# A change to a kernel

A Trainium2 kernel in raw Bass. Each change is traced through the code before it is run; then its result is given, and at the end why.

## The inputs

From the reference program:

~~~python
D_MODEL = 2048
BATCH = 1
SEQ = 256
DEPTH = 1
CHUNK = 64
Q_BLOCK = 128
ROPE_THETA = 10000.0
EPS = 1e-6
NEG = -1e30
A_HEADS = 8
A_QK_DIM = 64
A_V_DIM = 2 * A_QK_DIM
A_WIDTH = A_HEADS * A_V_DIM
B_HEADS = 16
B_KV_HEADS = 4
B_HEAD_DIM = 64
B_WIDTH = B_HEADS * B_HEAD_DIM
B_KV_WIDTH = B_KV_HEADS * B_HEAD_DIM
WINDOW = 128
WINDOW_CHUNKS = WINDOW // CHUNK
D_FF = 5632
CONV_WIDTH = 3
IN_SIZES = (A_HEADS * 2 * A_QK_DIM, A_HEADS * 2 * A_QK_DIM, A_WIDTH,
            B_WIDTH, B_KV_WIDTH, B_KV_WIDTH, D_MODEL, D_MODEL)
IN_WIDTH = sum(IN_SIZES)
N_MOD = 6
kernel_name = "hybrid_diffattn_swa_convffn_block"
_drawn_inputs = setup_inputs
def setup_inputs(seed: int = 0) -> dict:
    key = jax.random.key(seed)
    ks = jax.random.split(key, 24)
    L, D = DEPTH, D_MODEL
    f32 = jnp.float32
    def nrm(k, shape, s):
        return jax.random.normal(k, shape, f32) * s
    return {
        "x": nrm(ks[0], (BATCH, SEQ, D), 1.0),
        "c": nrm(ks[1], (BATCH, D), 1.0),
        "w_mod": nrm(ks[2], (L, D, N_MOD * D), 0.5 * D ** -0.5),
        "b_mod": nrm(ks[3], (L, N_MOD * D), 0.01),
        "g_pre_mix": 1.0 + nrm(ks[4], (L, D), 0.05),
        "g_post_mix": 1.0 + nrm(ks[5], (L, D), 0.05),
        "w_in": nrm(ks[6], (L, D, IN_WIDTH), D ** -0.5),
        "lambda_q1": nrm(ks[7], (L, A_QK_DIM), 0.1),
        "lambda_k1": nrm(ks[8], (L, A_QK_DIM), 0.1),
        "lambda_q2": nrm(ks[9], (L, A_QK_DIM), 0.1),
        "lambda_k2": nrm(ks[10], (L, A_QK_DIM), 0.1),
        "g_subln": 1.0 + nrm(ks[11], (L, A_V_DIM), 0.05),
        "w_proj_a": nrm(ks[12], (L, A_WIDTH, D), A_WIDTH ** -0.5),
        "w_proj_b": nrm(ks[13], (L, B_WIDTH, D), B_WIDTH ** -0.5),
        "sinks": nrm(ks[14], (L, B_HEADS), 0.5),
        "w_o": nrm(ks[15], (L, D, D), D ** -0.5),
        "g_pre_ffn": 1.0 + nrm(ks[16], (L, D), 0.05),
        "g_post_ffn": 1.0 + nrm(ks[17], (L, D), 0.05),
        "w_up": nrm(ks[18], (L, D, 2 * D_FF), D ** -0.5),
        "conv_w": nrm(ks[19], (L, CONV_WIDTH, 2 * D_FF), CONV_WIDTH ** -0.5),
        "conv_b": nrm(ks[20], (L, 2 * D_FF), 0.01),
        "w_down": nrm(ks[21], (L, D_FF, D), D_FF ** -0.5),
    }
def setup_inputs(seed=0):
    import zlib
    import numpy as np
    out = dict(_drawn_inputs(seed))
    spreads = {}
    factors = {'b_mod': 3.306,
     'g_pre_mix': 3.949,
     'g_post_mix': 3.579,
     'lambda_q1': 46.32,
     'lambda_k1': 64.0,
     'lambda_q2': 32.69,
     'lambda_k2': 50.164,
     'g_subln': 3.69,
     'sinks': 64.0,
     'g_pre_ffn': 2.965,
     'g_post_ffn': 4.076,
     'conv_b': 8.0}
    for name, (base, spread) in spreads.items():
        noise = np.random.default_rng([zlib.crc32(name.encode()), seed]).standard_normal(out[name].shape)
        drawn = base * np.exp(spread * noise) if base else spread * noise
        out[name] = __import__('jax').numpy.asarray(drawn.astype(out[name].dtype))
    for name, factor in factors.items():
        out[name] = (out[name] * factor).astype(out[name].dtype)
    return out
~~~

## The kernel

This version passes the check below. Parts that the changes do not touch are left out, as marked.

~~~python
from contextlib import ExitStack
import numpy as np
import concourse.bass as bass
from concourse import mybir
from concourse.bass import ds
ALU = mybir.AluOpType
ACT = mybir.ActivationFunctionType
AX = mybir.AxisListType
F32 = mybir.dt.float32
F32R = mybir.dt.float32r
BF16 = mybir.dt.bfloat16
P = 128
D = 2048
S = 256
NT = S // P
KD = D // P
CHUNK = 64
A_HEADS, A_V_DIM = 8, 128
B_HEADS, B_KV_HEADS, HEAD_DIM = 16, 4, 64
QA, KA, VA, QB, KB, VB, GA, GB = 0, 1024, 2048, 3072, 4096, 4352, 4608, 6656
D_FF = 5632
KF = D_FF // P
N_MOD = 6
EPS = 1e-6
NEG = -1e30
LAMBDA_INIT = 0.8 - 0.6
# ... lines 27 to 32 stand in the diff
W_K2048, W_K1024, W_DOWN = 8, 4, KF // 2
MU = 256
WITH_MOD = "WWMWWMWWMWWM"
PLAIN = "WWWWWWWW"
CREDIT = RAW
ONE = 1
E_AT, PT_AT, STAGE_AT = 0, 1536, 2688
Y_AT, YF_AT = 768, 1536
# ... lines 41 to 44 left out
class Tally:
    def __init__(self, sem):
        self.sem, self.k, self.step = sem, 0, None
# ... lines 48 to 52 left out
    def enter(self, i, per):
        self.step, self.start = (i, per), self.k
    def leave(self, times):
        assert self.k - self.start == self.step[1], (self.k - self.start, self.step[1])
        self.k = self.start + self.step[1] * times
        self.step = None
def build(nc, x, c, w_mod, b_mod, g_pre_mix, g_post_mix, w_in, lq1, lk1, lq2, lk2, g_subln,
          w_proj_a, w_proj_b, sinks, w_o, g_pre_ffn, g_post_ffn, w_up, conv_w, conv_b, w_down,
          identity_in, cos_in, sin_in, mask_q_in, mask_k_in, out):
    with ExitStack() as ctx:
        def sb(name, shape, dt=F32):
            return ctx.enter_context(nc.sbuf_tensor(name, shape, dt))
        def sem(name):
            return ctx.enter_context(nc.semaphore(name))
        raw = sb("raw", [P, RAW, 1024])
        w_hi = sb("w_hi", [P, HL, 2, 512], F32R)
        w_lo = sb("w_lo", [P, HL, 2, 512], F32R)
        xt = sb("xt", [P, KD, S])
        h_at = (nc.sbuf_base + 31) // 32 * 32
        h_hl = sb("h_hl", [P, KD, 2 * S], F32R)
# ... lines 73 to 96 left out
        rot = at("rot", 0, [P, 26, S])
        sig = at("sig", 0, [P, 2 * KD, S])
        q_raw = at("q_raw", 32 * KB1, [P, 26, S])
# ... lines 100 to 103 left out
        qk = at("qk", 74 * KB1, [P, 26, S])
# ... lines 105 to 109 left out
        psum = ctx.enter_context(nc.psum_tensor("psum", [P, 8, 512], F32))
        def scr(off, *shape):
            n = int(np.prod(shape))
            v = scratch[:, off:off + n]
            if len(shape) == 2:
                v = v.rearrange("p (a b) -> p a b", a=shape[0])
            return v
# ... lines 117 to 120 left out
        landed = [sem(f"landed{j}") for j in range(RAW)]
        hi_ready = sem("hi_ready")
        lo_ready = sem("lo_ready")
        slot_used = sem("slot_used")
        block_done = sem("block_done")
        block_free = sem("block_free")
        mac_step = sem("mac_step")
        mod_summed = sem("mod_summed")
        mod_kept = sem("mod_kept")
        s_vec, s_x, s_const, s_att_in = sem("s_vec"), sem("s_x"), sem("s_const"), sem("s_att_in")
        s_ones = sem("s_ones")
        s_vec_tr, s_vec_kept, s_silu, s_sig = sem("s_vec_tr"), sem("s_vec_kept"), sem("s_silu"), sem("s_sig")
        s_xtr, s_xt = sem("s_xtr"), sem("s_xt")
        sq_ready, sq_used = sem("sq_ready"), sem("sq_used")
        s_mean, s_root, s_rstd = sem("s_mean"), sem("s_root"), sem("s_rstd")
        norm_f, norm_hi, h_ready = sem("norm_f"), sem("norm_hi"), sem("h_ready")
        v_chain = sem("v_chain")
        s_lam_in, s_lam = sem("s_lam_in"), sem("s_lam")
        qk_cos, rot_done, rope_done, dup_done, staged = (sem("qk_cos"), sem("rot_done"), sem("rope_done"),
                                                         sem("dup_done"), sem("staged"))
        s_scores, s_nmax, s_exp, s_es_in, s_es = sem("s_scores"), sem("s_nmax"), sem("s_exp"), sem("s_es_in"), sem("s_es")
# ... lines 142 to 148 stand in the diff
        s_fin, s_out = sem("s_fin"), sem("s_out")
        att_free, s_clamp = sem("att_free"), sem("s_clamp")
        STAGES = [("qk", 4, 8, 1, WITH_MOD, 1), ("qb", 2, 8, 1, WITH_MOD, 1), ("kv", 1, 8, 1, WITH_MOD, 1),
                  ("va", 2, 8, 1, WITH_MOD, 1), ("gate", 8, 8, 1, WITH_MOD, 1), ("proj", 4, 8, 2, WITH_MOD, 1),
                  ("wo", 4, 8, 1, WITH_MOD, 1), ("upm", 7, 8, 1, WITH_MOD, 1), ("up", 15, 8, 1, PLAIN, 0),
                  ("down", 2, 44, 2, "W" * 44, 0)]
        A_UNITS = 16
        pos = {}
        w = g = u = lasts = 0
        r, m = 4 * A_UNITS, A_UNITS
        for name, its, ws, gs, pat, us in STAGES:
            assert r % RAW == 0 and len(pat) % RAW == 0
# ... lines 161 to 166 left out
        def loop(e, times, first=0):
            return e.Fori(first, times)
# ... lines 169 to 180 left out
        def _(sp):
            def slot_free(st, i, p):
# ... lines 183 to 188 left out
                else:
                    sp.wait_ge(lo_ready, CREDIT + q["w"] - (q["ws"] if back else 0) + q["ws"] * i + seen.count("W"))
            def load_m(m, quarter, j):
                sp.dma_start(raw_m(j), mod_v[quarter][:, :, ds(MU * m, MU)]).then_inc(landed[j], 32)
            def stage(st, i, sources):
                q = pos[st]
                for p, kind in enumerate(q["pat"]):
# ... lines 196 to 201 left out
                    for n, part in enumerate(parts):
                        dst = raw_w(p % RAW) if len(parts) == 1 else raw_w(p % RAW)[:, :, 256 * n:256 * n + 256]
                        sp.dma_start(dst, part).then_inc(landed[p % RAW], 32 // len(parts))
# ... lines 205 to 229 left out
            with loop(sp, pos["upm"]["its"]) as i:
                stage("upm", i, up(0))
            sp.wait_ge(mac_step, 16 * N_MOD * D // MU)
            sp.wait_ge(lo_ready, CREDIT + pos["up"]["w"])
            with loop(sp, pos["up"]["its"]) as i:
                stage("up", i, up(pos["upm"]["its"]))
            with loop(sp, 2) as i:
                stage("down", i, lambda i, n: [dn_v[n % W_DOWN][:, :, ds(1024 * i + 512 * (n // W_DOWN), 512)]])
            for t in range(NT):
                sp.wait_ge(s_fin, t + 1)
                sp.dma_start(out[0].rearrange("(t p) d -> t p d", p=P)[t], z_tok[:, t, :]).then_inc(s_out, 16)
            sp.wait_ge(s_out, 16 * NT)
# ... lines 242 to 251 stand in the diff
                    pool.dma_start(k_dup[dst:dst + 64].rearrange("p (a b) s -> p a b s", b=2)[:, :, src // 64, :],
                                   qk[src:src + 64, 24:26, :]).then_inc(dup_done, 16)
            pool.wait_ge(rope_done, 13)
            pool.wait_ge(dup_done, 64)
            with loop(pool, 4) as i:
                for half in range(2):
                    h = 2 * i + half
                    pool.wait_ge(s_scores, ONE + 2 * h)
                    pool.tensor_copy(scr(STAGE_AT, 4, S)[:, 0], qk[:, ds(h, 1), :].rearrange("p a s -> p (a s)"))
                    pool.tensor_copy(scr(STAGE_AT, 4, S)[:, 1], qk[:, ds(h + 8, 1), :].rearrange("p a s -> p (a s)"))
                    pool.tensor_copy(scr(STAGE_AT, 4, S)[:, 2], qk[:, ds(h + 16, 1), :].rearrange("p a s -> p (a s)"))
                    pool.tensor_copy(scr(STAGE_AT, 4, S)[:, 3],
                                     k_dup[:, ds(i, 1), :].rearrange("p a s -> p (a s)")).then_inc(staged, 1)
        @block.scalar
        def _(act):
# ... lines 267 to 279 left out
            for k, v in enumerate((lq1, lk1, lq2, lk2)):
                act.dma_start(lam_rows[:, k, :], v.partition_broadcast(P) if v.shape[0] != 1 else v.broadcast_to([P, 64])).then_inc(s_att_in, 16)
            act.dma_start(sink[:, :], sinks.broadcast_to([P, B_HEADS])).then_inc(s_att_in, 16)
# ... lines 283 to 288 left out
            for q in range(8):
                act.wait_ge(s_xtr, q + 1)
                act.activation(xt[:, 2 * q:2 * q + 2, :].rearrange("p a s -> p (a s)"), psum[:, q % 4, :],
                               ACT.Copy).then_inc(s_xt, 1)
            def squares(src, n0):
                for j in range(KD // 2):
                    if n0 + j >= 2:
                        act.wait_ge(sq_used, n0 + j - 1)
# ... lines 297 to 302 left out
            def norm_round(n0):
                for j in range(KD // 2):
                    act.wait_ge(norm_f, n0 + j + 1)
                    act.activation(h_hl[:, 2 * j:2 * j + 2, 0:S], scr(NORM_AT, 2, 512)[:, j % 2].rearrange("p (a s) -> p a s", a=2),
                                   ACT.Copy).then_inc(norm_hi, 1)
# ... lines 308 to 311 left out
            def keep_mod(m):
                act.wait_ge(mod_summed, m + 3)
                for b in range(2):
                    last = act.activation(mod_t[:, ds(2 * m + b, 1)] if not isinstance(m, int) else mod_t[:, 2 * m + b:2 * m + b + 1],
                                          psum[:, 4, b:b + 1], ACT.Identity,
                                          bias=bmod_t[:, ds(2 * m + b, 1)] if not isinstance(m, int) else bmod_t[:, 2 * m + b:2 * m + b + 1])
                last.then_inc(mod_kept, 1)
# ... lines 319 to 321 left out
            def round_w(st, i, t):
                q = pos[st]
                per = q["ws"] // q["gs"]
                p = spots(q["pat"])[t]
                act.wait_ge(landed[p % RAW], 32 * (q["r"] // RAW + p // RAW + 1) + 32 * (len(q["pat"]) // RAW) * i)
                grp, s = divmod(t, per)
                if s == 1:
                    act.wait_ge(block_done, ONE + 4 * (q["g"] + grp) + 4 * q["gs"] * i)
                else:
                    act.wait_ge(slot_used, q["used"] + (q["ws"] - q["gs"]) * i + grp * (per - 1) + max(s - 1, 0))
                act.activation(w_hi[:, t % HL], raw_w(p % RAW), ACT.Copy).then_inc(hi_ready, 1)
            def blk(st, i, grp, b):
                q = pos[st]
                act.wait_ge(block_done, ONE + 4 * (q["g"] + grp) + 4 * q["gs"] * i + b + 1)
            for t in range(HL):
                act.wait_ge(landed[t], 32 * (pos["qk"]["r"] // RAW + 1))
                act.activation(w_hi[:, t], raw_w(t), ACT.Copy).then_inc(hi_ready, 1)
            def group(st, i, evacuate, grp=0, last=False):
                q = pos[st]
                per = q["ws"] // q["gs"]
                for t in range(grp * per + 2, grp * per + per):
                    round_w(st, i, t)
                if not last:
                    round_w(st, i, grp * per + per)
                for b in range(NBLK):
# ... lines 347 to 353 stand in the diff
                    blk(st, i, 0, b)
                    act.activation(q_raw[:, ds(4 * i + first + b, 1), :].rearrange("p a s -> p (a s)"), psum[:, b, 0:S],
                                   ACT.Copy).then_inc(block_free, 1)
                group(st, i, evacuate)
            with loop(act, 4) as i:
                raw_q("qk", i, 0)
            with loop(act, 2) as i:
                raw_q("qb", i, 16)
            def take_kv(b):
                blk("kv", 0, 0, b)
                dst = v_tok[:, b, 1024:1280] if b < 2 else q_raw[:, 24 + b - 2, :]
                act.activation(dst, psum[:, b, 0:256], ACT.Copy).then_inc(block_free, 1)
            group("kv", 0, take_kv)
            with loop(act, 2) as i:
                def take_va(b):
                    if b < NT:
                        blk("va", i, 0, b)
                        act.activation(v_tok[:, b, ds(512 * i, 512)], psum[:, b, :], ACT.Copy).then_inc(block_free, 1 if b == 0 else 3)
                group("va", i, take_va)
            act.wait_ge(rope_done, 13)
            with loop(act, 8) as i:
# ... lines 375 to 390 left out
                for k in range(3):
                    act.wait_ge(s_ptr, 3 * i + k + 1)
                    act.activation(scr(PT_AT, 3, 384)[:, k], psum[:, 4 + k, 0:384], ACT.Copy).then_inc(s_pt, 1)
# ... lines 394 to 401 left out
                last.then_inc(s_ssq, 1)
                act.wait_ge(s_split, i + 1)
                act.activation(small[:, SQR:SQR + 4], small[:, SPL:SPL + 4], ACT.Sqrt).then_inc(s_sqrt, 1)
                round_w("gate", i, 8)
                for b in range(NBLK):
                    blk("gate", i, 0, b)
                    act.activation(sig[:, ds(4 * i + b, 1), :].rearrange("p a s -> p (a s)"), psum[:, b, 0:S],
                                   ACT.Copy).then_inc(block_free, 1)
# ... lines 410 to 424 stand in the diff
                    blk("wo", i, 0, b)
                    act.activation(y_t[:, ds(4 * i + b, 1), :].rearrange("p a s -> p (a s)"), psum[:, b, 0:S], ACT.Copy,
                                   scale=gain[:, 1, ds(4 * i + b, 1)])
                    act.wait_ge(sq_used, 7 + 4 * i)
                    act.activation(scr(SQ_AT, 4, S)[:, b], psum[:, b, 0:S], ACT.Square).then_inc(block_free, 1)
                group("wo", i, take_y)
            root(1)
            for j in range(KD // 2):
# ... lines 433 to 439 left out
            def up(st, i, first):
                n = pos[st]["g"] - pos["upm"]["g"]
                def take_u(b):
                    if b == 0:
                        act.wait_ge(conv_step, ONE + 12 * n + 12 * i)
                    blk(st, i, 0, b)
                    act.activation(scr(U_AT, 4, S)[:, b], psum[:, b, 0:S], ACT.Copy).then_inc(block_free, 1)
                group(st, i, take_u)
                act.wait_ge(conv_step, ONE + 12 * n + 12 * i + 6)
                act.wait_ge(act_ready, ONE + i + n)
# ... lines 450 to 454 left out
            def take_z(i, grp, b):
                n = 2 * i + grp
                blk("down", i, grp, b)
                if b == 0:
                    act.wait_ge(z_tr, ONE + n)
                act.activation(scr(Z_AT, 4, S)[:, b], psum[:, b, 0:S], ACT.Copy, scale=gain[:, 3, ds(4 * n + b, 1)])
                act.activation(scr(ZSQ_AT, 4, S)[:, b], psum[:, b, 0:S], ACT.Square).then_inc(block_free, 1)
            act.wait_ge(s_gate, 9)
# ... lines 463 to 468 left out
        def _(dve):
            chain = Tally(v_chain)
            def link(ins):
                ins.then_inc(v_chain, 1)
                dve.wait_ge(v_chain, chain.next())
# ... lines 474 to 486 left out
            def mac(m, quarter, j, landed_at, pair=None, spare=2):
# ... lines 488 to 491 left out
                for k in range(4):
                    kt = 4 * quarter + k
                    scalar = silu_c[:, kt:kt + 1]
                    if kt < 2:
                        dve.tensor_scalar(a[:, k], raw_m(j)[:, k], scalar, None, ALU.mult).then_inc(mac_step, 1)
                    else:
                        dve.wait_ge(mac_step, 16 * m + kt - 1)
                        dve.scalar_tensor_tensor(a[:, k % 2], raw_m(j)[:, k], scalar, a[:, k % 2],
                                                 ALU.mult, ALU.add).then_inc(mac_step, 1)
            def mean(n):
                dve.tensor_scalar(rstd[:, :], psum[:, 5, 0:S], 1.0 / D, EPS, ALU.mult, ALU.add).then_inc(s_mean, 1)
# ... lines 503 to 513 left out
            link(dve.tensor_tensor(lam_rows[:, 0:4:2, :], lam_rows[:, 0:4:2, :], lam_rows[:, 1:4:2, :], ALU.mult))
            dve.tensor_reduce(lam[:, 0:2], lam_rows[:, 0:4:2, :], AX.X, ALU.add).then_inc(s_lam_in, 1)
            dve.tensor_scalar(neg_sink[:, :], sink[:, :], -1.0, None, ALU.mult)
            dve.wait_ge(s_const, 64)
            dve.tensor_copy(mask_q[:, :], mask_f[:, 0:128])
            dve.tensor_copy(mask_k[:, :, :].rearrange("p a b -> p (a b)"), mask_f[:, 128:896])
            dve.wait_ge(s_lam, 1)
            link(dve.tensor_tensor(lam[:, 4:5], lam[:, 3:4], lam[:, 2:3], ALU.subtract))
            link(dve.tensor_scalar(lam[:, 4:5], lam[:, 4:5], LAMBDA_INIT, None, ALU.subtract))
            with loop(dve, A_UNITS // 2, 1) as i:
                two_units(i)
# ... lines 525 to 531 stand in the diff
                        v = tmp[:, j % 2].rearrange("p (a s) -> p a s", a=2)
                        link(dve.tensor_tensor(v, xt[:, 2 * j:2 * j + 2, :],
                                               rstd[:, :].rearrange("p (a s) -> p a s", a=1).broadcast_to([P, 2, S]), ALU.mult))
                        for k in range(2):
                            b = 2 * j + k
                            last = dve.tensor_scalar(scr(NORM_AT, 2, 512)[:, j % 2, S * k:S * k + S], tmp[:, j % 2, S * k:S * k + S],
                                                     gain[:, row, b:b + 1], mod_t[:, KD * shift_part + b:KD * shift_part + b + 1],
                                                     ALU.mult, ALU.add)
# ... lines 540 to 553 stand in the diff
                dve.tensor_tensor(w_lo[:, t % HL], raw_w(spots(q["pat"])[t] % RAW), w_hi[:, t % HL].bitcast(F32),
                                  ALU.subtract).then_inc(lo_ready, 1)
            def unit(st, i, k):
                q = pos[st]
                p = [p for p, kind in enumerate(q["pat"]) if kind == "M"][k]
                mac(q["m"] + i, k, p % RAW, 32 * (q["r"] // RAW + p // RAW + 1) + 32 * (len(q["pat"]) // RAW) * i)
            def weights(st, i, first, last, after=None):
                for t in range(first, last + 1):
                    if pos[st]["us"] and t % 2 == 0:
                        unit(st, i, t // 2 - 1)
                    rest_w(st, i, t)
                    if after:
                        after(t)
            for t in range(HL):
                dve.wait_ge(hi_ready, t + 1)
                dve.tensor_tensor(w_lo[:, t], raw_w(t), w_hi[:, t].bitcast(F32), ALU.subtract).then_inc(lo_ready, 1)
            cos_b = cos_t.rearrange("p (a s) -> p a s", a=1)
            sin_b = sin_t.rearrange("p (a s) -> p a s", a=1)
            def times_cos(st, i, first):
                dve.wait_ge(block_free, NBLK + 4 * (pos[st]["g"] + 1) + 4 * i)
                dve.tensor_tensor(qk[:, ds(4 * i + first, 4), :], q_raw[:, ds(4 * i + first, 4), :],
                                  cos_b.broadcast_to([P, 4, S]), ALU.mult).then_inc(qk_cos, 1)
            with loop(dve, 4) as i:
                weights("qk", i, 2, 9)
                times_cos("qk", i, 0)
# ... lines 579 to 600 stand in the diff
                weights("gate", i, 2, 2)
                for pair in range(2):
                    dve.wait_ge(s_scores, ONE + 2 * i + pair + 1)
                    for qt in range(NT):
                        lo, n = (0, 128) if qt == 0 else (128, 256)
                        c0 = NMAX + 4 * pair + 2 * qt
                        last = dve.tensor_reduce(small[:, c0:c0 + 2], psum[:, 4 + 2 * pair:6 + 2 * pair, lo:lo + n], AX.X,
                                                 ALU.max, negate=True)
                    link(last)
                    if pair == 0:
                        dve.tensor_scalar(small[:, NB:NB + 4], small[:, NMAX:NMAX + 4], SCALE, None, ALU.mult).then_inc(s_nmax, 1)
# ... lines 612 to 647 left out
                dve.tensor_scalar(small[:, SPL + 2:SPL + 4], small[:, SS + 2:SS + 4], 1.0 / A_V_DIM, 2.0 ** -40,
                                  ALU.mult, ALU.max).then_inc(s_split, 1)
# ... lines 650 to 671 left out
                link(dve.tensor_copy(yf[:, 1], psum[:, 6, S:2 * S]))
                dst = y_ab[:, :, :].rearrange("p (a h) s -> p a h s", a=2)
                def part(a, lo):
                    return y_ab[:, ds(i + 8 * a, 1), lo:lo + S].rearrange("p a s -> p (a s)")
                for a in range(2):
                    last = dve.tensor_copy(part(a, 0), yf[:, a])
                last.then_inc(y_ready, 1)
                dve.wait_ge(y_ready, ONE + 2 * i + 1)
                for a in range(2):
                    last = dve.tensor_tensor(part(a, S), yf[:, a], part(a, 0).bitcast(F32), ALU.subtract)
                last.then_inc(y_ready, 1)
                rest_w("gate", i, 9)
# ... lines 684 to 705 stand in the diff
                weights("wo", i, 2, 9)
            dve.wait_ge(s_vec_tr, 4)
            mean(1)
            for j in range(KD // 2):
                yv = y_t[:, 2 * j:2 * j + 2, :]
                xv = xt[:, 2 * j:2 * j + 2, :]
                link(dve.tensor_tensor(yv, yv, rstd[:, :].rearrange("p (a s) -> p a s", a=1).broadcast_to([P, 2, S]), ALU.mult))
                dve.tensor_tensor(xv, xv, yv, ALU.add).then_inc(att_free, 1)
            dve.wait_ge(mod_kept, ONE + pos["upm"]["m"])
# ... lines 715 to 727 stand in the diff
                            if k == 0:
                                dve.wait_ge(block_free, NBLK + 4 * g + 4 * i + b + 1)
                                if half == 0:
                                    dve.wait_ge(s_gelu, ONE + n + i)
                                ins = dve.tensor_scalar(a[:, b], u[:, b], conv_t[:, 2, ds(ch, 1)], conv_t[:, 3, ds(ch, 1)],
                                                        ALU.mult, ALU.add)
                            else:
                                dve.wait_ge(conv_step, ONE + 12 * n + 12 * i + 6 * half + 2 * k + b % 2 - 1)
# ... lines 736 to 742 stand in the diff
                link(dve.tensor_tensor(f, f, a[:, 2:4], ALU.mult))
                hi = act_hl[:, ds(2 * (i + first), 2), 0:S]
                link(dve.tensor_copy(hi, f))
                dve.tensor_tensor(act_hl[:, ds(2 * (i + first), 2), S:2 * S], f, hi.bitcast(F32), ALU.subtract).then_inc(act_ready, 1)
            for st, first in (("upm", 0), ("up", pos["upm"]["its"])):
                with loop(dve, pos[st]["its"]) as i:
                    chain.enter(i, 2)
                    up(st, i, first)
                    chain.leave(pos[st]["its"])
            dve.wait_ge(mod_kept, ONE + N_MOD * D // MU)
            dve.tensor_tensor(gain[:, 3, :], mod_t[:, 5 * KD:6 * KD], vec_t[:, 64:80], ALU.mult).then_inc(s_gate, 1)
# ... lines 754 to 758 left out
            def take_z(gidx):
                dve.wait_ge(z_tr, ONE + gidx + 1)
# ... lines 761 to 764 left out
            for n in range(4):
                i, grp = divmod(n, 2)
# ... lines 767 to 776 left out
            for t in range(NT):
                dve.scalar_tensor_tensor(z_tok[:, t, :], z_tok[:, t, :], small[:, t:t + 1], x2_tok[:, t, :],
                                         ALU.mult, ALU.add).then_inc(s_fin, 1)
        @block.tensor
        def _(pe):
# ... lines 782 to 790 left out
            pe.wait_ge(s_x, 16 * NT)
            for q in range(8):
# ... lines 793 to 798 left out
                last.then_inc(s_xtr, 1)
            pe.wait_ge(s_ones, 1)
            def sum_squares(n0):
                for j in range(KD // 2):
                    pe.wait_ge(sq_ready, n0 + j + 1)
# ... lines 804 to 810 left out
            def mod_sum(m, pair=None):
                a = acc if pair is None else pair
                pe.wait_ge(mac_step, 16 * m + 16)
                pe.wait_ge(mod_kept, ONE + m)
# ... lines 815 to 822 left out
            def slot_wait(sem_, st, i, s, credit=0):
                q = pos[st]
                pe.wait_ge(sem_, credit + q["w"] + q["ws"] * i + s + 1)
            def features(st, i, rhs, banks=range(NBLK), slots=W_K2048, grp=0, need=None, after=None, chunk_rows=2):
                q = pos[st]
                g4 = 4 * (q["g"] + grp) + 4 * q["gs"] * i
                for s in range(slots):
                    t = grp * slots + s
                    h = t % HL
                    slot_wait(hi_ready, st, i, t)
                    if need:
                        need(s)
                    def mm(b, k, part):
                        kt = 2 * s + k
                        wv = w_lo if part == 2 else w_hi
                        x_at = S if part == 1 else 0
                        return pe.matmul(psum[:, b, 0:S], wv[:, h, k, 128 * b:128 * b + 128],
                                         rhs(kt)[:, x_at:x_at + S], start=(s == 0 and k == 0 and part == 0),
                                         stop=(s == slots - 1 and k == 1 and part == 2))
                    if s < slots - 1:
                        for b in banks:
                            if s == 0:
                                pe.wait_ge(block_free, g4 + b + 1)
                            for k in range(2):
                                for part in (0, 1):
                                    mm(b, k, part)
                        slot_wait(lo_ready, st, i, t, CREDIT)
                        for b in banks:
                            for k in range(2):
                                last = mm(b, k, 2)
                        last.then_inc(slot_used, 1)
                    else:
                        slot_wait(lo_ready, st, i, t, CREDIT)
                        for b in banks:
                            for k in range(2):
                                for part in (0, 1, 2):
                                    last = mm(b, k, part)
                            last.then_inc(block_done, 1)
                    if after:
                        after(s)
            def h_rows(kt):
                return h_hl[:, kt, :]
            def mod_after(st, i, at=7):
                return lambda s: mod_sum(pos[st]["m"] + i) if s == at else None
            first_h = lambda s: pe.wait_ge(h_ready, s + 1)
            with loop(pe, 4) as i:
                features("qk", i, h_rows, need=first_h, after=mod_after("qk", i))
            with loop(pe, 2) as i:
                features("qb", i, h_rows, after=mod_after("qb", i))
            def tokens(st, i, col0, n, kb=False):
                q = pos[st]
# ... lines 874 to 906 stand in the diff
                        mod_sum(q["m"] + i)
            tokens("kv", 0, 256, 256, kb=True)
            with loop(pe, 2) as i:
                tokens("va", i, 0, 512)
            stage_v = scr(STAGE_AT, 4, S)
            e_v = scr(E_AT, 4, 384)
            pt_v = scr(PT_AT, 3, 384)
            def scores(i, pair):
# ... lines 915 to 922 left out
            def gate_after(i):
                def after(s):
                    if s == 0:
                        pe.wait_ge(staged, i + 1)
                        pe.wait_ge(mod_kept, ONE + pos["gate"]["m"] + i)
                        scores(i, 0)
                        pe.wait_ge(y_ready, ONE + 2 * i)
# ... lines 930 to 961 left out
            with loop(pe, 8) as i:
                features("gate", i, h_rows, after=gate_after(i))
            pe.wait_ge(y_ready, ONE + 16)
            with loop(pe, 4) as i:
                for grp in range(2):
                    def after(s, grp=grp):
                        if grp == 1 and s == 3:
                            mod_sum(pos["proj"]["m"] + i)
                    features("proj", i, lambda kt, grp=grp: y_ab[:, 8 * grp + kt, :], slots=W_K1024, grp=grp, after=after)
            def y_squares(g):
                pe.wait_ge(block_free, NBLK + 4 * pos["wo"]["g"] + 4 * g + 4)
                for b in range(NBLK):
# ... lines 974 to 987 stand in the diff
            with loop(pe, pos["upm"]["its"]) as i:
                features("upm", i, h_rows, need=second_h, after=mod_after("upm", i))
            with loop(pe, pos["up"]["its"]) as i:
                features("up", i, h_rows)
            for q in range(8):
                if q >= 4:
                    pe.wait_ge(s_x2, q - 3)
                for t in range(NT):
# ... lines 996 to 999 left out
            pe.wait_ge(act_ready, ONE + 22)
            pe.wait_ge(s_x2, 8)
            def z_out(g):
                pe.wait_ge(block_free, NBLK + 4 * pos["down"]["g"] + 4 * g + 4)
# ... lines 1004 to 1008 left out
                for t in range(NT):
                    for b in range(NBLK):
                        first = isinstance(g, int) and g == 0 and b == 0
# ... lines 1012 to 1016 left out
            for g in range(4):
                i, grp = g // 2, g % 2
                features("down", i, lambda kt: act_hl[:, kt, :], slots=W_DOWN, grp=grp,
                         after=lambda s: z_out(g - 1) if s == 3 and g >= 1 else None)
# ... lines 1021 to 1035 left out
    for half in range(2):
# ... lines 1037 to 1060 left out
~~~

## The check

Each version is built for the chip and then run in the instruction-level simulator with its race detector on. The run must end, and the outputs must be finite and agree with the reference within bounds. A version can fail by a data race, a semaphore race, a deadlock, NaN or inf, wrong values, a read of memory that it has not written, or a refusal by the build. The simulator fills memory that was never written with NaN and refuses most reads of bytes that still belong to an earlier tile.

## Change 1, to the kernel above

~~~diff
--- before.py
+++ after.py
@@ -27,6 +27,7 @@
 SCALE = float(HEAD_DIM) ** -0.5
 LIMIT, SHRINK = 2.0 ** 58, 2.0 ** -70
 IS_BIG, OVERFLOWS = LIMIT ** 2 * SHRINK ** 2, 2.0 ** 128 * SHRINK ** 2
+KB_PIECE = 6
 RAW = 4
 HL = 2
 NBLK = 4
@@ -142,7 +143,7 @@
         s_comb, s_ptr, s_pt, s_pv = sem("s_comb"), sem("s_ptr"), sem("s_pt"), sem("s_pv")
         s_ssq, s_split, s_sqrt, s_y, s_ytr, y_ready = (sem("s_ssq"), sem("s_split"), sem("s_sqrt"), sem("s_y"),
                                                        sem("s_ytr"), sem("y_ready"))
-        s_gate, m_ready = sem("s_gate"), sem("m_ready")
+        s_gate = sem("s_gate")
         conv_step, s_gelu, act_ready = sem("conv_step"), sem("s_gelu"), sem("act_ready")
         z_ready, z_tr, z_kept = sem("z_ready"), sem("z_tr"), sem("z_kept")
         s_x2tr, s_x2 = sem("s_x2tr"), sem("s_x2")
@@ -242,10 +243,16 @@
         @block.gpsimd
         def _(pool):
             pool.memset(ones[:, :], 1.0).then_inc(s_ones, 1)
-            pool.wait_ge(block_free, NBLK + 4 * (pos["kv"]["g"] + 1))
-            for a, b in ((0, 32), (32, 0), (64, 96), (96, 64)):
-                pool.dma_start(rot[a:a + 32], q_raw[b:b + 32]).then_inc(rot_done, 16)
-            pool.wait_ge(rope_done, 1)
+            def swap(first, n, group):
+                pool.wait_ge(block_free, NBLK + 4 * (group + 1))
+                for a, b in ((0, 32), (32, 0), (64, 96), (96, 64)):
+                    pool.dma_start(rot[a:a + 32, ds(first, n), :], q_raw[b:b + 32, ds(first, n), :]).then_inc(rot_done, 16)
+                pool.wait_ge(rot_done, 64 * group + 64)
+            pool.wait_ge(s_xtr, 8)
+            with loop(pool, 6) as i:
+                swap(4 * i, 4, i)
+            swap(24, 2, 6)
+            pool.wait_ge(rope_done, KB_PIECE + 1)
             pool.wait_ge(mac_step, 16 * A_UNITS)
             for src in (0, 64):
                 for dst in (0, 64):
@@ -347,7 +354,7 @@
                     evacuate(b)
                 if not last:
                     round_w(st, i, grp * per + per + 1)
-                if q["us"]:
+                if q["us"] and grp == q["gs"] - 1:
                     keep_mod(q["m"] + i)
             def raw_q(st, i, first):
                 def evacuate(b):
@@ -410,15 +417,17 @@
                 round_w("gate", i, 9)
                 keep_mod(pos["gate"]["m"] + i)
             with loop(act, 4) as i:
-                act.wait_ge(block_free, NBLK + 4 * pos["proj"]["g"])
-                for k in range(2):
-                    v = sig[:, ds(16 * k + 4 * i, 4), :]
+                for grp in range(2):
+                    def take_proj(b):
+                        blk("proj", i, grp, b)
+                        if grp == 0 and b == 0:
+                            act.wait_ge(h_ready, 8 + i)
+                        act.activation(scr(1024 * grp, 4, S)[:, b], psum[:, b, 0:S], ACT.Copy).then_inc(block_free, 1)
+                    if grp == 0:
+                        act.wait_ge(block_free, NBLK + 4 * pos["proj"]["g"])
+                    v = sig[:, ds(16 * grp + 4 * i, 4), :]
                     act.activation(v, v, ACT.Sigmoid).then_inc(s_gate, 1)
-                for t in range(2, 10):
-                    round_w("proj", i, t)
-                keep_mod(pos["proj"]["m"] + i)
-                act.wait_ge(m_ready, i + 1)
-                act.activation(h_hl[:, ds(4 * i, 4), 0:S], scr(0, 4, S), ACT.Copy).then_inc(norm_hi, 1)
+                    group("proj", i, take_proj, grp)
             act.wait_ge(att_free, 4)
             with loop(act, 4) as i:
                 def take_y(b):
@@ -525,7 +534,7 @@
             def modulated(row, scale_part, vec_col):
                 link(dve.scalar_tensor_tensor(gain[:, row, :], mod_t[:, KD * scale_part:KD * scale_part + KD], 1.0,
                                               vec_t[:, vec_col:vec_col + 16], ALU.add, ALU.mult))
-            def make_h(n0, row, shift_part):
+            def make_h(n0, hi0, row, shift_part):
                 tmp = scr(E_AT + 512, 2, 512)
                 for j in range(KD // 2 + 1):
                     if j < KD // 2:
@@ -540,14 +549,14 @@
                         last.then_inc(norm_f, 1)
                     if j >= 1:
                         q = j - 1
-                        dve.wait_ge(norm_hi, n0 + q + 1)
+                        dve.wait_ge(norm_hi, hi0 + q + 1)
                         dve.tensor_tensor(h_hl[:, 2 * q:2 * q + 2, S:2 * S],
                                           scr(NORM_AT, 2, 512)[:, q % 2].rearrange("p (a s) -> p a s", a=2),
                                           h_hl[:, 2 * q:2 * q + 2, 0:S].bitcast(F32), ALU.subtract).then_inc(h_ready, 1)
                         dve.wait_ge(h_ready, n0 + q + 1)
             dve.wait_ge(mod_kept, ONE + A_UNITS)
             modulated(0, 1, 16)
-            make_h(0, 0, 0)
+            make_h(0, 0, 0, 0)
             def rest_w(st, i, t):
                 q = pos[st]
                 dve.wait_ge(hi_ready, q["w"] + q["ws"] * i + t + 1)
@@ -579,22 +588,23 @@
             with loop(dve, 2) as i:
                 weights("qb", i, 2, 9)
                 times_cos("qb", i, 16)
-            weights("kv", 0, 2, 9)
+            dve.wait_ge(qk_cos, 6)
+            pieces = [0, 2, 4, 6, 8, 10, 24, 12, 14, 16, 18, 20, 22]
+            assert pieces.index(24) == KB_PIECE
+            def rope(times, first, t):
+                if t not in times:
+                    return
+                n = first + times.index(t)
+                b = pieces[n]
+                dve.wait_ge(rot_done, 64 * 7 if b == 24 else 64 * (b // 4 + 1))
+                link(dve.tensor_tensor(rot[:, b:b + 2, :], rot[:, b:b + 2, :], sin_b.broadcast_to([P, 2, S]), ALU.mult))
+                dve.tensor_tensor(qk[:, b:b + 2, :], qk[:, b:b + 2, :], rot[:, b:b + 2, :], ALU.add).then_inc(rope_done, 1)
+            weights("kv", 0, 2, 9, lambda t: rope((3, 5, 7, 8, 9), 0, t))
             dve.wait_ge(block_free, NBLK + 4 * (pos["kv"]["g"] + 1))
             dve.tensor_tensor(qk[:, 24:26, :], q_raw[:, 24:26, :], cos_b.broadcast_to([P, 2, S]), ALU.mult).then_inc(qk_cos, 1)
             dve.wait_ge(qk_cos, 7)
-            pieces = [24] + list(range(0, 24, 2))
-            def rope(t, i):
-                if i == 0 and t < 6:
-                    return
-                if i == 0 and t == 6:
-                    dve.wait_ge(rot_done, 64)
-                n = t - 6 if i == 0 else 2 + t
-                for b in ([pieces[n]] if n < 11 else pieces[n:n + 2]):
-                    link(dve.tensor_tensor(rot[:, b:b + 2, :], rot[:, b:b + 2, :], sin_b.broadcast_to([P, 2, S]), ALU.mult))
-                    dve.tensor_tensor(qk[:, b:b + 2, :], qk[:, b:b + 2, :], rot[:, b:b + 2, :], ALU.add).then_inc(rope_done, 1)
-            for i in range(2):
-                weights("va", i, 2, 9, lambda t: rope(t, i))
+            weights("va", 0, 2, 9, lambda t: rope((3, 5, 7, 9), 5, t))
+            weights("va", 1, 2, 9, lambda t: rope((3, 4, 5, 6), 9, t))
             LINKS = 13
             with loop(dve, 8) as i:
                 chain.enter(i, LINKS)
@@ -684,22 +694,19 @@
                 dve.wait_ge(y_ready, ONE + 2 * i + 2)
             chain.leave(8)
             with loop(dve, 4) as i:
+                chain.enter(i, 4)
                 q = pos["proj"]
                 for grp in range(2):
                     weights("proj", i, 4 * grp + 2, 4 * grp + 5)
-                    dve.wait_ge(s_gate, 2 * i + 2)
-                    if grp == 0:
-                        dve.wait_ge(h_ready, 8 + i)
-                    for b in range(NBLK):
-                        dve.wait_ge(block_done, ONE + 4 * (q["g"] + grp) + 8 * i + b + 1)
-                        dve.tensor_tensor(scr(1024 * grp, 4, S)[:, b], psum[:, b, 0:S],
-                                          sig[:, ds(16 * grp + 4 * i + b, 1), :].rearrange("p a s -> p (a s)"),
-                                          ALU.mult).then_inc(block_free, 1)
-                dve.wait_ge(block_free, NBLK + 4 * q["g"] + 8 * i + 8)
-                dve.tensor_tensor(scr(0, 1024), scr(0, 1024), scr(1024, 1024), ALU.add).then_inc(m_ready, 1)
-                dve.wait_ge(norm_hi, 8 + i + 1)
-                dve.tensor_tensor(h_hl[:, ds(4 * i, 4), S:2 * S], scr(0, 4, S), h_hl[:, ds(4 * i, 4), 0:S].bitcast(F32),
-                                  ALU.subtract).then_inc(h_ready, 1)
+                    dve.wait_ge(s_gate, 2 * i + grp + 1)
+                    dve.wait_ge(block_free, NBLK + 4 * (q["g"] + grp) + 8 * i + 4)
+                    f = scr(1024 * grp, 4, S)
+                    link(dve.tensor_tensor(f, f, sig[:, ds(16 * grp + 4 * i, 4), :], ALU.mult))
+                link(dve.tensor_tensor(scr(0, 4, S), scr(0, 4, S), scr(1024, 4, S), ALU.add))
+                hi = h_hl[:, ds(4 * i, 4), 0:S]
+                link(dve.tensor_copy(hi, scr(0, 4, S)))
+                dve.tensor_tensor(h_hl[:, ds(4 * i, 4), S:2 * S], scr(0, 4, S), hi.bitcast(F32), ALU.subtract).then_inc(h_ready, 1)
+            chain.leave(4)
             dve.wait_ge(mod_kept, ONE + 3 * KD // 2)
             dve.tensor_tensor(gain[:, 1, :], mod_t[:, 2 * KD:3 * KD], vec_t[:, 32:48], ALU.mult).then_inc(att_free, 4)
             with loop(dve, 4) as i:
@@ -715,13 +722,15 @@
             modulated(2, 4, 48)
             dve.wait_ge(s_vec_tr, 5)
             mean(2)
-            make_h(12, 2, 3)
+            make_h(12, 8, 2, 3)
             def up(st, i, first):
                 g = pos[st]["g"]
                 n = g - pos["upm"]["g"]
                 weights(st, i, 2, 8)
                 a, u = scr(CONV_AT, 4, S), scr(U_AT, 4, S)
                 for half in range(2):
+                    if half == 1:
+                        rest_w(st, i, 9)
                     for k in range(3):
                         for b in (2 * half, 2 * half + 1):
                             ch = 2 * i + 2 * first + b if b < 2 else 2 * i + 2 * first + KF + b - 2
@@ -736,7 +745,6 @@
                                 ins = dve.scalar_tensor_tensor(a[:, b, k:S], u[:, b, 0:S - k], conv_t[:, 2 - k, ds(ch, 1)],
                                                                a[:, b, k:S], ALU.mult, ALU.add)
                             ins.then_inc(conv_step, 1)
-                rest_w(st, i, 9)
                 dve.wait_ge(conv_step, ONE + 12 * n + 12 * i + 12)
                 dve.wait_ge(s_gelu, ONE + n + i + 1)
                 f = scr(GELU_AT, 2, S)
@@ -874,33 +882,30 @@
                 g4 = 4 * q["g"] + 4 * i
                 for s in range(W_K2048):
                     h = s % HL
+                    def mm_tokens(t, k, part):
+                        kt, x_at = 2 * s + k, (S if part == 1 else 0) + 128 * t
+                        wv = w_lo if part == 2 else w_hi
+                        return pe.matmul(psum[:, t, 0:n], h_hl[:, kt, x_at:x_at + 128], wv[:, h, k, col0:col0 + n],
+                                         start=(s == 0 and k == 0 and part == 0), stop=(s == 7 and k == 1 and part == 2))
+                    def mm_features(b, k, part):
+                        kt, x_at = 2 * s + k, S if part == 1 else 0
+                        wv = w_lo if part == 2 else w_hi
+                        return pe.matmul(psum[:, 2 + b, 0:S], wv[:, h, k, 128 * b:128 * b + 128], h_hl[:, kt, x_at:x_at + S],
+                                         start=(s == 0 and k == 0 and part == 0), stop=(s == 7 and k == 1 and part == 2))
+                    jobs = [(mm_tokens, t) for t in range(NT)] + ([(mm_features, b) for b in range(2)] if kb else [])
                     slot_wait(hi_ready, st, i, s)
-                    slot_wait(lo_ready, st, i, s, CREDIT)
                     if s == 0:
                         pe.wait_ge(block_free, g4 + NBLK)
-                    for t in range(NT):
+                    for mm, b in jobs:
                         for k in range(2):
-                            kt = 2 * s + k
-                            for part in range(3):
-                                x_at = (S if part == 1 else 0) + 128 * t
-                                wv = w_lo if part == 2 else w_hi
-                                last = pe.matmul(psum[:, t, 0:n], h_hl[:, kt, x_at:x_at + 128], wv[:, h, k, col0:col0 + n],
-                                                 start=(s == 0 and k == 0 and part == 0),
-                                                 stop=(s == 7 and k == 1 and part == 2))
+                            for part in (0, 1):
+                                mm(b, k, part)
+                    slot_wait(lo_ready, st, i, s, CREDIT)
+                    for n_job, (mm, b) in enumerate(jobs):
+                        for k in range(2):
+                            last = mm(b, k, 2)
                         if s == 7:
-                            last.then_inc(block_done, 1 if kb or t == 0 else 3)
-                    if kb:
-                        for b in range(2):
-                            for k in range(2):
-                                kt = 2 * s + k
-                                for part in range(3):
-                                    x_at = S if part == 1 else 0
-                                    wv = w_lo if part == 2 else w_hi
-                                    last = pe.matmul(psum[:, 2 + b, 0:S], wv[:, h, k, 128 * b:128 * b + 128],
-                                                     h_hl[:, kt, x_at:x_at + S], start=(s == 0 and k == 0 and part == 0),
-                                                     stop=(s == 7 and k == 1 and part == 2))
-                            if s == 7:
-                                last.then_inc(block_done, 1)
+                            last.then_inc(block_done, 1 if kb or n_job == 0 else 3)
                     if s < 7:
                         last.then_inc(slot_used, 1)
                     if s == 7:
@@ -974,14 +979,13 @@
                     last = pe.matmul(psum[:, 5, 0:S], ones[:, :], scr(SQ_AT, 4, S)[:, b], start=(g == 0 and b == 0),
                                      stop=(g == 3 and b == 3))
                 last.then_inc(sq_used, 4) if g < 3 else last.then_inc(s_vec_tr, 1)
-            pe.wait_ge(h_ready, 12)
             for i in range(4):
                 def after(s, i=i):
                     if s == 2 and i >= 1:
                         y_squares(i - 1)
                     if s == 7:
                         mod_sum(pos["wo"]["m"] + i)
-                features("wo", i, h_rows, after=after)
+                features("wo", i, h_rows, after=after, need=lambda s: pe.wait_ge(h_ready, 9 + s // 2))
             y_squares(3)
             sum_squares(8)
             second_h = lambda s: pe.wait_ge(h_ready, 12 + s + 1)
~~~

### Trace

**1. Hunks, in order.**
- `KB_PIECE = 6` is added and `m_ready` is dropped.
- Pool: the four whole-`rot` DMAs become `swap` per group, with new waits on `s_xtr`, `block_free` and `rot_done`. The `rope_done` wait rises to 7.
- ACT `group`: `keep_mod` runs only when `grp == gs-1`.
- ACT proj: it now evacuates PSUM banks 0-3 into `scr(0)` and `scr(1024)`, and no longer writes `h_hl`.
- DVE `make_h` gains `hi0`.
- DVE rope: new piece order and places in kv/va.
- DVE proj: `block_done` waits become `block_free` waits, with four chain links and a DVE rounding of `h_hl`.
- DVE up: `rest_w(st, i, 9)` moves between the halves.
- PE `tokens`: hi parts come first, then lo.
- PE wo: `h_ready` waits per slot.

**2. Swap counts.** `swap(4*i, 4, i)` waits `block_free >= NBLK + 4*(group+1)`.
- Group 0 needs 8, which is the 4 credits plus qk iteration 0's four copies into `q_raw[:, 0:4]`.
- Group 3 needs 20, the last qk iteration. Group 5 needs 28, the second qb iteration, which covers pieces 20..23.
- `swap(24, 2, 6)` needs 32, which kv's four `take_kv` copies supply.

Each group adds 4 x 16 = 64 to `rot_done`, and Pool waits `64 * group + 64` before issuing the next. Could DVE's `64 * (b // 4 + 1)` be met by a later group's early engine increments? The DMA page of the Trainium skill warns of exactly this mixing for DMAs in flight that share a semaphore. It closes here: no later group is issued before the full earlier count, and within a group the wait is for all four DMAs.

**3. Earlier writes into `rot`.** `rot` is at arena offset 0 and 26 KiB long, and is now written after qk group 0 instead of after kv. What lives there earlier stands in left-out lines. The startup users visible in print are finished: qk's slots each wait `first_h`, up to `h_ready` 8, which follows `mod_kept, ONE + A_UNITS`. `pool.wait_ge(s_xtr, 8)` covers the x transposes as well. `q_raw` (32-58 KiB) and `qk` (74-100 KiB) do not meet `rot`. `v_tok` was already written in kv before the old swap and had to survive it. Nothing printed uses the range during qk or qb.

**4. Rope schedule.** `pieces` has 13 entries with 24 at index 6, so the assert holds.
- kv, t = 3,5,7,8,9: n = 0..4, b = 0,2,4,6,8.
- va 0, t = 3,5,7,9: n = 5..8, b = 10,24,12,14.
- va 1, t = 3,4,5,6: n = 9..12, b = 16,18,20,22.

That makes 13 `rope_done` increments, in DVE order. Before n=0 DVE waits `qk_cos` 6, all the qk and qb products. Before b=24 it waits `qk_cos` 7 and then `rot_done` 448. Pool's `rope_done >= 7` is exactly the completion of n=6, so `k_dup` copies a finished `qk[:, 24:26]`. Each rot product is linked before its sum reads it.

Can the 448 wait hang? Group 6 needs kv's copies, which DVE has already waited for itself, and Pool waits for no rope before that DMA. `sig` overwrites `rot` only after ACT's `rope_done` 13.

**5. ACT proj rounding.** per = 4. Group 0 rounds t=2,3,4, evacuates, then rounds t=5. Group 1 does 6,7,8, evacuates, then 9 and `keep_mod`. That is t=2..9 once each, as before.
- t=4 waits `used + 6i + 3`, the release of t=2 that held slot 0.
- t=5 waits `ONE + 4*(g+1) + 8i`, all four banks of group 0, hence t=3 read.
- t=9 waits the same for group 1.

DVE's `weights("proj", i, 2, 5)` needs t=5, which follows ACT's evacuation, which follows PE group 0. PE group 0 needs lo for t up to 3 only. No cycle. `mod_sum` follows group 1's s=3, and its quarter 3 is computed at t=8, whose round precedes evacuation; `keep_mod` comes last. For all other `us` stages gs = 1, so the new condition changes nothing there.

**6. Scratch reuse in proj.** ACT now writes `scr(0)` and `scr(1024)`, floats 0..2047, over E, Y, PT and yf. At i=0 the first copy waits `blk("proj", 0, 0, 0)`. PE reached that only after `y_ready, ONE + 16`, posted by DVE's last reads of `yf`. PE's own reads of E, PT and Y precede its proj matmuls, which the Trainium skill's TensorE page says complete in program order. At i=1 ACT waits `h_ready` 9. DVE posts that after the linked add that read `scr(1024)`, and with the subtract that read `scr(0)`. At i=3 it waits 11. Group 1's copies follow in ACT order. All closed.

**7. DVE proj arithmetic.** For group grp DVE waits `s_gate` 2i+grp+1, one sigmoid per group, and `block_free` `NBLK + 4*(g+grp) + 8i + 4`, all four ACT copies. Shapes are [P,4,S] on both sides. Links: two products, the add, the copy = 4, which matches `chain.enter(i, 4)` and `leave(4)`. `h_hl` hi is rounded by `tensor_copy` into F32R and linked, then subtracted through `bitcast(F32)`. PE's gate reads of `h_hl` precede proj's `block_done`, so the overwrite is ordered. `s_gate` still totals 8, and 9 after the later gain.

**8. `norm_hi` and `h_ready`.** ACT no longer adds 4 to `norm_hi`, so it stands at 8 before the second norm. `make_h(12, 8, 2, 3)` waits 9..16 on `norm_hi` and counts `h_ready` 13..20, which fits `second_h`'s `12 + s + 1`. `norm_f` was not changed by proj before either. The caller of `norm_round` is left out; its `norm_f` base is unaffected.

**9. PE wo.** `need` waits `9 + s // 2`: s=0,1 (kt 0..3) need 9, the write of `h_hl[0:4]`; s=7 (kt 14,15) needs 12. Each row block is waited for before use, with both halves included.

**10. PE tokens.** Banks: tokens t in 0,1, features in 2,3, one accumulation group per bank. `start` only at s=0, k=0, part 0, which is still each bank's first matmul. `stop` at s=7, k=1, part 2, still the last. Hi matmuls wait `hi_ready`; part 2 waits `lo_ready`. `block_done`: kv gets four single increments, va 1 then 3. `slot_used` is posted by the last job's last matmul. `n` stays the width, because the enumerator is `n_job`.

**11. Up.** DVE's moved `rest_w(…, 9)` needs ACT's t=9. That comes after four evacuations whose only DVE wait is `conv_step, ONE + 12*n + 12*i`, the previous iteration's total. ACT's wait for `+6` comes after the group, and half 0 has issued its six by then. No deadlock.

**12. Remaining.** `m_ready` has no printed user left. Dynamic slices on SBUF in Pool's DMAs keep partitions in dim 0 and 1024 contiguous floats, within rows.

**13. Weighing.** No count, order or shape above fails. The riskiest new access is the early DMA write into `rot`, closed by its `block_free` wait, which implies `h_ready` 8, together with `s_xtr` 8; the arena layout is unseen, which leaves some doubt. Next is ACT's write over the attention scratch, closed by `pe.wait_ge(y_ready, ONE + 16)`. The forecast is a pass.

Verdict before the run: it passes the check (chance of passing: 85 in 100).

### Result

The version passed the check.

## Why change 1 passed

A near version failed with a semaphore race:

~~~text
SemaphoreRace: DVE (I-3683) waits for semaphore $135 rot_done >= 64, which can be met by Pool (I-1440) (incremented it to 16), Pool (I-1445) (incremented it to 32), Pool (I-1458) (incremented it to 48), Pool (I-1463) (incremented it to 64) and also by Pool (I-1440) (incremented it to 336), Pool (I-1445) (incremented it to 352), Pool (I-1458) (incremented it to 368), Pool (I-1463) (incremented it to 384): on hardware the wait may pass after either.
~~~

From that version to this one:

~~~diff
--- before.py
+++ after.py
@@ -248,8 +248,9 @@
                 for a, b in ((0, 32), (32, 0), (64, 96), (96, 64)):
                     pool.dma_start(rot[a:a + 32, ds(first, n), :], q_raw[b:b + 32, ds(first, n), :]).then_inc(rot_done, 16)
+                pool.wait_ge(rot_done, 64 * group + 64)
             pool.wait_ge(s_xtr, 8)
             with loop(pool, 6) as i:
                 swap(4 * i, 4, i)
-            swap(24, 2, pos["kv"]["g"])
+            swap(24, 2, 6)
             pool.wait_ge(rope_done, KB_PIECE + 1)
             pool.wait_ge(mac_step, 16 * A_UNITS)
~~~

The riskiest place is the single semaphore `rot_done`, which now counts seven groups of four DMAs while DVE waits for partial totals, `64 * (b // 4 + 1)`. The line that keeps it sound is `pool.wait_ge(rot_done, 64 * group + 64)` at the end of `swap`. Group 1's DMAs are issued only after group 0's four have reached the full 64, and so on up to 448, so each total has one possible source.

The near version lacked that line. Its message names DVE's wait for `rot_done >= 64`, met by Pool's four DMAs at 16 to 64 and also by the same four instructions at 336 to 384. The latter range is trip 5 of the loop: 5 x 64 = 320, plus 16 to 64. The other differing argument, `pos["kv"]["g"]` against `6`, is likely the same number, since qk and qb make 4 + 2 groups and `g` starts at 0.

The rule comes from the message and from the Trainium skill's DMA page: DMAs in flight that share a semaphore can fill each other's count, and completion is not in issue order. On a chip DVE could read unfinished rows of `rot`; that was not run. Within one group sharing is harmless, because DVE waits for all four.

The trace in hindsight. The forecast was right. Step 2 decided it: it asked whether a later group's early engine increments could meet `64 * (b // 4 + 1)` and closed it with `64 * group + 64`, the line the near version lacked. Step 3 rested on left-out lines for the early users of `rot`, and step 8 on the unseen `norm_f` base. The pass settles, for the simulator, that the early writes into `rot` race with no earlier access.

To carry over. When one burst of DMAs on a shared semaphore is split into several groups with a consumer waiting for partial totals, check that the groups beyond each total waited for are issued only after that total's full count has arrived, or after the wait itself.
